# A change to a kernel

A Trainium2 kernel in raw Bass. Each change is traced through the code before it is run; then its result is given, and at the end why.

## The inputs

From the reference program:

~~~python
D_MODEL = 2048
BATCH = 1
SEQ = 256
DEPTH = 1
CHUNK = 64
Q_BLOCK = 128
ATTN_WIDTH = D_MODEL // 2
SSM_WIDTH = D_MODEL - ATTN_WIDTH
N_HEADS = 8
HEAD_DIM = ATTN_WIDTH // (2 * N_HEADS)
V_DIM = 2 * HEAD_DIM
ROT_DIM = HEAD_DIM // 4
ROPE_THETA = 500000.0
SSM_GROUP = 16
N_SSM_GROUPS = SSM_WIDTH // SSM_GROUP
SSM_STATE = 64
D_FF = 256 * ((8 * D_MODEL // 3 + 255) // 256)
IN_COLS = 3 * ATTN_WIDTH + SSM_WIDTH
N_MOD = 9
EPS = 1e-6
NEG_INF = -1e30
kernel_name = "hymba_diffattn_s5_macaron_block"
~~~

The reference program's inputs, by name, type and shape:

~~~text
x: float32 [1, 256, 2048]
c: float32 [1, 2048]
positions: int32 [1, 256]
w_ada: float32 [1, 2048, 18432]
b_ada: float32 [1, 18432]
ffn1_norm: float32 [1, 2048]
ffn1_w1: float32 [1, 2048, 5632]
ffn1_w3: float32 [1, 2048, 5632]
ffn1_w2: float32 [1, 5632, 2048]
mix_norm: float32 [1, 2048]
w_in: float32 [1, 2048, 4096]
q_norm: float32 [1, 64]
k_norm: float32 [1, 64]
lambda_q1: float32 [1, 64]
lambda_k1: float32 [1, 64]
lambda_q2: float32 [1, 64]
lambda_k2: float32 [1, 64]
attn_subln: float32 [1, 128]
ssm_a_re: float32 [1, 64, 64]
ssm_a_im: float32 [1, 64, 64]
ssm_log_dt: float32 [1, 64]
ssm_b_re: float32 [1, 64, 64, 16]
ssm_b_im: float32 [1, 64, 64, 16]
ssm_c_re: float32 [1, 64, 16, 64]
ssm_c_im: float32 [1, 64, 16, 64]
ssm_d: float32 [1, 64, 16]
w_glu: float32 [1, 1024, 1024]
b_glu: float32 [1, 1024]
ssm_out_norm: float32 [1, 1024]
w_out: float32 [1, 2048, 2048]
ffn2_norm: float32 [1, 2048]
ffn2_w1: float32 [1, 2048, 5632]
ffn2_w3: float32 [1, 2048, 5632]
ffn2_w2: float32 [1, 5632, 2048]
~~~

## The kernel

This version passes the check below. Parts that the changes do not touch are left out, as marked.

~~~python
from contextlib import ExitStack
import numpy as np
import concourse.bass as bass
from concourse import mybir
F32 = mybir.dt.float32
F32R = mybir.dt.float32r
I32 = mybir.dt.int32
ACT = mybir.ActivationFunctionType
ALU = mybir.AluOpType
AX = mybir.AxisListType
P = 128
D = 2048
T = 256
TT = T // P
KD = D // P
NB = 512
F = 5632
THIRDS = (4, 4, 3)
AW = 1024
SW = 1024
HEADS = 8
HD = 64
ROT = 16
GROUPS = 64
GC = 16
ST = 64
NT = GROUPS * ST // P
# ... lines 28 to 33 stand in the diff
TWO_PI = 2.0 * np.pi
C1 = 6.28125
C2 = float(np.float32(np.floor((TWO_PI - C1) * 2 ** 21) / 2 ** 21))
C3 = float(np.float32(TWO_PI - C1 - C2))
INV_FREQ = [float(v) for v in (np.float32(500000.0) ** (-np.arange(0, 16, 2, dtype=np.float32) / np.float32(16)))]
SIN_SCALE = float(np.nextafter(np.float32(TWO_PI), np.float32(0)))
FFN_QUADS = sum(8 * n + 4 * n for n in THIRDS)
Q_FFN1 = 0
Q_WIN = FFN_QUADS
Q_GLU = Q_WIN + 32
Q_OUT = Q_GLU + 4
Q_FFN2 = Q_OUT + 16
# ... lines 46 to 51 left out
T_H1 = 0
T_FFN1 = 8
T_H2 = T_FFN1 + 2 * sum(THIRDS)
T_U = T_H2 + 8
# ... lines 56 to 61 left out
T_AO = T_A2 + 2 * HEADS - A_FIRST
T_H3 = T_AO + 4
T_FFN2 = T_H3 + 8
# ... lines 65 to 75 left out
def build(nc, x, c, positions, w_ada, b_ada, ffn1_norm, ffn1_w1, ffn1_w3, ffn1_w2,
# ... lines 77 to 81 left out
    with ctx:
        def sb(name, shape, dt=F32):
            return ctx.enter_context(nc.sbuf_tensor(name, [P] + shape, dt))
        def overlay(first, *specs):
            with ExitStack() as s:
                if first:
                    s.enter_context(nc.sbuf_tensor(f"skip_{specs[0][0]}", [P, first // 4], F32))
                return [s.enter_context(nc.sbuf_tensor(n, [P] + shape, dt)) for n, shape, dt in specs]
        def sem(name):
            return ctx.enter_context(nc.semaphore(name))
        X = sb("X", [TT, D])
        raw = sb("raw", [4, 4, NB])
# ... lines 94 to 108 left out
        cond = sb("cond", [KD])
# ... lines 110 to 162 left out
            24 * K, ("sm", [2, 2, T], F32), ("pr", [2, 2, T], F32), ("aw", [2, T], F32), ("at", [2, T], F32))
        (o_sq,) = overlay(58 * K, ("o_sq", [2, P], F32))
        def ps(name, n):
            return ctx.enter_context(nc.psum_tensor(name, [P, n, NB], F32))
        acc_a = ps("acc_a", 2)
        acc_b = ps("acc_b", 2)
        tr = ps("tr", 2)
        misc = ps("misc", 2)
        pairs = [acc_a, acc_b]
        raw_landed = [sem(f"raw_landed{i}") for i in range(4)]
        ada_landed = [sem(f"ada_landed{i}") for i in range(2)]
        rounded = sem("rounded")
# ... lines 175 to 180 stand in the diff
        tr_written = sem("tr_written")
        tr_hi = sem("tr_hi")
        tr_free = sem("tr_free")
        gate_diag = sem("gate_diag")
        gate_bcast = sem("gate_bcast")
        gate_saved = sem("gate_saved")
        x_added = sem("x_added")
        small_in = sem("small_in")
        x_in = sem("x_in")
        out_done = sem("out_done")
        const_ready = sem("const_ready")
        cols_t = sem("cols_t")
# ... lines 193 to 202 left out
        cond_r = sem("cond_ready")
# ... lines 204 to 253 left out
        def cols512(v, k, n):
            return v[:, 4 * k:4 * k + 4, bass.ds(n * NB, NB)]
        def thirds(q0, j0, t0):
            blk = 0
            for n in THIRDS:
                yield blk, n, q0, q0 + 8 * n, j0, t0
                blk, q0, j0, t0 = blk + n, q0 + 12 * n, j0 + n + 2, t0 + 2 * n
# ... lines 261 to 268 left out
        def ada_up(layer, t, s, i):
            if layer == 1 and t == 0:
                return ADA_UP1[0] + s // 4, 2 * i, s % 4, s // 4, False
            if s < 4 and (layer == 1 or t == 0):
                return (ADA_UP1[t], i, s, 1, True) if layer == 1 else (ADA_UP2, i, s, 0, not isinstance(i, int))
# ... lines 274 to 278 left out
        def ada_done_up(layer, t, s, i):
            if layer == 1 and t == 0:
                if s == 4:
                    return [(ADA_UP1[0], 2 * i, 0)]
                if s == 0 and not isinstance(i, int):
                    return [(ADA_UP1[0] - 1, 2 * i, 1)]
            elif s == 4 and layer == 1:
                return [(ADA_UP1[t], i, 1)]
            elif s == 4 and t == 0:
                return [(ADA_UP2, i, 0)]
            return []
        def ada_done_down(layer, t, s):
            if layer == 1 and t == 0 and s == 0:
                return [(ADA_UP1[0] + 2 * THIRDS[0] - 1, 0, 1)]
            if layer == 1 and s in (4, 8, min(12, 4 * THIRDS[t] - 1)):
# ... lines 294 to 299 stand in the diff
            return small[:, 96 + 8 * (i % 2):104 + 8 * (i % 2)]
        def tile_steps(s):
            if s < FIRST_STEP:
                return []
            return range((s - FIRST_STEP) * NT // (32 - FIRST_STEP), (s + 1 - FIRST_STEP) * NT // (32 - FIRST_STEP))
        block = ctx.enter_context(nc.Block())
        @block.sync
        def _(sp):
# ... lines 308 to 324 stand in the diff
            col(c.rearrange("a (k p) -> (a k) p", p=P), 0, 16, 1)
            col(ssm_a_re[0].rearrange("(r g) p -> r (g p)", g=2), 0, 32, 0)
            col(ssm_a_im[0].rearrange("(r g) p -> r (g p)", g=2), 32, 32, 0)
            sp.dma_start(small[64:96, 24:26], ssm_log_dt[0].rearrange("(r g) -> r g", g=2)).then_inc(small_in, 16)
            col(ffn1_norm.rearrange("a (k p) -> (a k) p", p=P), 16, 16, 1)
            col(mix_norm.rearrange("a (k p) -> (a k) p", p=P), 32, 16, 1)
            col(ffn2_norm.rearrange("a (k p) -> (a k) p", p=P), 48, 16, 1)
            col(ssm_out_norm.rearrange("a (k p) -> (a k) p", p=P), 64, 8, 1)
            col(attn_subln, 72, 1, 1)
            ba = b_ada.rearrange("a (k p) -> (a k) p", p=P)
            col(ba[0:128], 0, 128, 2)
            col(ba[128:144], 0, 16, 3)
            for dst, src in ((bnat_re, ssm_b_re), (bnat_im, ssm_b_im)):
                bv = src[0].rearrange("(r g) p c -> (g p) r c", g=2)
                sp.dma_start(dst[:], bv).then_inc(small_in, 16)
            for dst, src in ((cnat_re, ssm_c_re), (cnat_im, ssm_c_im)):
                cv = src[0].rearrange("(j g) c p -> (g c) j p", g=8)
                for h in range(2):
                    sp.dma_start(dst[:, :, 64 * h:64 * h + 64], cv).then_inc(small_in, 16)
            sp.dma_start(X[:], x_v).then_inc(x_in, 16)
            looped(sp, ADA_FIRST, load_first_ada)
            def ffn(layer, q0, j0, t0, w1, w3, w2):
                for t, (blk, n, qu, qd, _, _) in enumerate(thirds(q0, j0, t0)):
                    def up(i):
                        for s in range(8):
                            load_quad(qu + s, 8 * i, cols512((w1, w3)[s // 4], s % 4, blk + i))
                            if layer == 2 and t == 0 and s == 0 and isinstance(i, int):
                                sp.wait_ge(x_added, XA_FFN2)
                            a = ada_up(layer, t, s, i)
                            if a:
                                load_ada(*a[:3])
                    looped(sp, n, up)
                    for s in range(4 * n):
                        load_quad(qd + s, 0, cols512(w2[:, 4 * blk:4 * (blk + n)], s % n, s // n))
                        a = ada_down(layer, t, s)
                        if a:
                            load_ada(*a[:3])
            ffn(1, Q_FFN1, J_FFN1, T_FFN1, w1a, w3a, w2a)
            for s in range(32):
                load_quad(Q_WIN + s, 0, cols512(win_v, s % 4, WIN_JOBS[s // 4]))
                if s == 4:
                    sp.wait_ge(tr_free, T_H2 + 8)
                    sp.dma_start(dskip[:], ssm_d.rearrange("a g c -> a (g c)").to_broadcast([P, SW]))\
                        .then_inc(mix_in, 16)
                    sp.dma_start(qkn[:, 0], q_norm.to_broadcast([P, HD])).then_inc(mix2_in, 16)
                    sp.dma_start(qkn[:, 1], k_norm.to_broadcast([P, HD])).then_inc(mix2_in, 16)
                    sp.wait_ge(gain_ones, 1)
                    for w, gain in enumerate((q_norm, k_norm)):
                        for p0 in (ROT, HD + ROT):
                            sp.dma_start(gain_col[p0:p0 + HD - ROT, w:w + 1],
                                         gain[:, ROT:HD].rearrange("a d -> d a")).then_inc(mix2_in, 16)
                    for i, v in enumerate((lambda_q1, lambda_k1, lambda_q2, lambda_k2)):
                        sp.dma_start(lamv[:, i], v.to_broadcast([P, HD])).then_inc(mix2_in, 16)
                    sp.dma_start(posi[:], positions.rearrange("a (t p) -> p (a t)", p=P),
                                 allow_slow_non_contiguous=True).then_inc(mix2_in, 16)
                    sp.dma_start(posr[:], positions.to_broadcast([P, T])).then_inc(mix2_in, 16)
            for s in range(4):
                load_quad(Q_GLU + s, 0, cols512(glu_v, s % 2, s // 2))
            sp.wait_ge(ysum_ready, 2)
            sp.dma_start(bglu_b[:], b_glu.to_broadcast([P, SW])).then_inc(mix2_in, 16)
            for s in range(16):
                load_quad(Q_OUT + s, 0, cols512(wout_v, 2 * (1 - s // 8) + s % 2, s // 2 % 4))
            ffn(2, Q_FFN2, J_FFN2, T_FFN2, w1b, w3b, w2b)
            for n in range(4):
                sp.wait_ge(x_added, XA_FFN2 + 16 + 2 * n + 2)
                sp.dma_start(out_v[:, :, n * NB:(n + 1) * NB], X[:, :, n * NB:(n + 1) * NB]).then_inc(out_done, 16)
            sp.wait_ge(out_done, 64)
        @block.scalar
        def _(act):
            def round_quad(q, di):
                act.wait_ge(raw_landed[q % 4], 16 * (ADA_FIRST + q // 4 + 1) + 4 * di)
                if q >= 2 or not isinstance(di, int):
                    act.wait_ge(quads_used, q - 1 + di)
                nc.scalar.activation(w_hi[:, q % 2], raw[:, q % 4], ACT.Copy).then_inc(rounded, 1)
            def save_mod(b, db):
                act.wait_ge(cols_reduced, b + db + 1)
                nc.scalar.activation(mod[:, bass.ds(4 * b + 4 * db, 4)], misc[:, 0, 0:4], ACT.Copy).then_inc(mod_saved, 1)
            def h_norm(base, x_ready_n):
                if x_ready_n:
                    act.wait_ge(x_added, x_ready_n)
                else:
                    act.wait_ge(x_in, 16)
                for t in range(TT):
                    nc.scalar.activation(xs[:, t], X[:, t], ACT.Square, accum_out=ssq[:, t:t + 1]).then_inc(ssum, 1)
            def hi_scaled(bank, m, hi, k0, scale, bias):
                act.wait_ge(tr_written, bank + 1)
                for kk in range(2):
                    k = 2 * m + kk
                    last = nc.scalar.activation(hi[:, k0 + k], tr[:, bank % 2, kk * T:(kk + 1) * T], ACT.Identity,
                                                bias=bias(k), scale=scale(k))
                last.then_inc(tr_hi, 1)
# ... lines 416 to 425 stand in the diff
                                     tr[:, b], ACT.Copy).then_inc(tr_hi, 1)
            def save_gate(gg, n):
                act.wait_ge(gate_bcast, gg + 1)
                nc.scalar.activation(gate[:, n * NB:(n + 1) * NB], misc[:, 1], ACT.Copy).then_inc(gate_saved, 1)
            def ffn(layer, q0, j0, t0):
                for t, (blk, n, qu, qd, jp, tb) in enumerate(thirds(q0, j0, t0)):
                    def silu(i):
                        act.wait_ge(quads_used, qu + 4 + 8 * i)
                        if jp or not isinstance(i, int):
                            act.wait_ge(job_read[1], jp + i)
                        nc.scalar.activation(s1[:], acc_a[:], ACT.Silu).then_inc(job_read[0], 1)
# ... lines 437 to 443 stand in the diff
                                    hi_gt((tb, 2 * i - 2), i - 1, b)
                            if s == 5:
                                silu(i)
                            for b, db, _ in ada_done_up(layer, t, s - 1, i):
                                save_mod(b, db)
                    looped(act, n, up)
                    for s in range(4 * n):
                        round_quad(qd + s, 0)
                        if s == 2:
                            for b in range(2):
                                hi_gt((tb, 2 * n - 2), n - 1, b)
                        for b, db, _ in ada_done_down(layer, t, s - 1):
                            save_mod(b, db)
                        if t == 0 and s % n == 1:
                            save_gate((0, 8)[layer - 1] + s // n, s // n)
                    for b, db, _ in ada_done_down(layer, t, 4 * n - 1):
                        save_mod(b, db)
            def save_proj(j):
                act.wait_ge(quads_used, Q_WIN + 4 * j + 4)
# ... lines 463 to 467 left out
            for i, (c0, n) in enumerate(((0, 96), (96, 73), (C_BADA, 128), (C_BADA + 128, 16))):
                act.wait_ge(cols_t, i + 1)
                nc.scalar.activation(cols[:, c0:c0 + n], tr[:, i % 2, 0:n], ACT.Copy).then_inc(cols_saved, 1)
                if i == 1:
                    act.wait_ge(cols_saved, 2)
                    nc.scalar.activation(cond[:], cols[:, C_COND:C_COND + 16], ACT.Silu).then_inc(cond_r, 1)
# ... lines 474 to 479 left out
            nc.scalar.activation(sc[:, 5], sc[:, 4], ACT.Abs).then_inc(act_c, 1)
            nc.scalar.activation(sc[:, 6], sc[:, 4], ACT.Sin, scale=-SIN_SCALE).then_inc(act_c, 1)
            act.wait_ge(act_c, 3)
            nc.scalar.activation(sc[:, 7], sc[:, 5], ACT.Sin, scale=-SIN_SCALE, bias=half_pi[:, 0:1])\
                .then_inc(act_c, 1)
            save_mod(1, 0)
            save_mod(2, 0)
            for i in range(8):
                act.wait_ge(cols_t, 4 + i + 1)
                dst = (bt_re, bt_im)[i // 4][:, 2 * (i % 4):2 * (i % 4) + 2].rearrange("p a b -> p (a b)")
                nc.scalar.activation(dst, tr[:, i % 2, 0:256], ACT.Copy).then_inc(cols_saved, 1)
# ... lines 491 to 504 stand in the diff
                ins.then_inc(act_c, 1)
            def phase_parts(r):
                kp, xx, yy = parts[r % 2]
                if r >= 2:
                    act.wait_ge(nf_ready, r - 1)
                step(nc.scalar.activation(kp[:], iota_t[:], ACT.Identity, scale=psi[:, r:r + 1], bias=magic[:, 0:1]))
                nc.scalar.activation(xx[:], iota_t[:], ACT.Copy, scale=psi_hi[:, r:r + 1])
                nc.scalar.activation(yy[:], iota_t[:], ACT.Copy, scale=psi_lo[:, r:r + 1])
                act.wait_ge(act_c, steps[0])
                nc.scalar.activation(kp[:], kp[:], ACT.Identity, bias=magic[:, 1:2]).then_inc(parts_ready, 1)
            def angles():
# ... lines 516 to 526 left out
                    act.wait_ge(cs_ready, r)
                if r == 3:
                    act.wait_ge(u_scaled, 1)
                if r >= 4:
                    act.wait_ge(prods, r - 3)
                step(nc.scalar.activation(ab[:], nf[:, r % 2], ACT.Abs))
                nc.scalar.activation(cs[r % 4][:, 1], nf[:, r % 2], ACT.Sin, scale=-SIN_SCALE)
                act.wait_ge(act_c, steps[0])
                nc.scalar.activation(cs[r % 4][:, 0], ab[:], ACT.Sin, scale=-SIN_SCALE, bias=half_pi[:, 0:1])\
                    .then_inc(cs_ready, 1)
            def gelu(hf):
                act.wait_ge(ysum_ready, hf + 1)
# ... lines 539 to 545 stand in the diff
                if s == 9:
                    for m in range(4):
                        copy_bank(T_U + m, ut[:, 2 * m:2 * m + 2].rearrange("p k t -> p (k t)"))
                if s == 0:
                    phase_parts(0)
                    phase_parts(1)
                if s == 1 or s == 2:
                    cos_sin(s - 1)
                    phase_parts(s + 1)
                if s == 7:
                    angles()
                for r in tile_steps(s - 1):
# ... lines 558 to 563 left out
            round_quad(Q_GLU + 1, 0)
# ... lines 565 to 580 left out
            round_quad(Q_GLU + 2, 0)
            save_gate(4, 0)
            round_quad(Q_GLU + 3, 0)
            sigmoid(0)
            round_quad(Q_OUT, 0)
# ... lines 586 to 593 left out
            round_quad(Q_OUT + 1, 0)
            sigmoid(1)
            def exps(i):
                act.wait_ge(mx_ready, i + 1)
                st = stat(i)
                for cc in range(2):
                    last = nc.scalar.activation(pr[:, i % 2, cc], sm[:, i % 2, cc], ACT.Exp, bias=st[:, cc:cc + 1],
                                                accum_out=st[:, 2 + cc:3 + cc])
                last.then_inc(p_ready, 1)
# ... lines 603 to 629 left out
            for s in range(8):
# ... lines 631 to 633 left out
                if s:
                    round_quad(Q_OUT + s + 1, 0)
                if steps:
                    attend(steps[1])
                if attention_steps(s) and attention_steps(s)[-1] == 2 * HEADS - 1:
                    output(2 * HEADS - 1)
            for m in range(4):
                bank = T_AO + m
                act.wait_ge(tr_written, bank + 1)
                nc.scalar.activation(h_hi[:, 2 * m:2 * m + 2].rearrange("p k t -> p (k t)"), tr[:, bank % 2], ACT.Copy,
                                     scale=small[:, 16:17]).then_inc(tr_hi, 1)
            for s in range(9, 16):
                round_quad(Q_OUT + s, 0)
# ... lines 647 to 653 stand in the diff
            chain = [0]
            rms = [0]
            added = [0]
            v = nc.vector
            def link(ins):
                chain[0] += 1
                ins.then_inc(dve_c, 1)
                dve.wait_ge(dve_c, chain[0])
            def split_quad(q, di):
                dve.wait_ge(rounded, q + 1 + di)
                if q >= 2 or not isinstance(di, int):
                    dve.wait_ge(quads_used, q - 1 + di)
                v.tensor_tensor(w_lo[:, q % 2], raw[:, q % 4], w_hi[:, q % 2].bitcast(F32), ALU.subtract)\
                    .then_inc(split, 1)
            def ada_quad(b, db, k, buf, strict=False):
                if b < ADA_FIRST:
                    src = raw[:, k]
                    dve.wait_ge(raw_landed[k], 16 * (b + 1))
# ... lines 672 to 686 stand in the diff
                dve.wait_ge(mod_saved, 12 * sub + 8)
                s0 = 48 * sub
                v.tensor_tensor(h_shift[:], mod[:, s0:s0 + 16], cols[:, C_BADA + s0:C_BADA + s0 + 16], ALU.add)
                link(v.tensor_tensor(gate_col[:], mod[:, s0 + 16:s0 + 32],
                                     cols[:, C_BADA + s0 + 16:C_BADA + s0 + 32], ALU.add))
                v.scalar_tensor_tensor(h_scale[:], gate_col[:], 1.0, cols[:, norm_c:norm_c + 16], ALU.add, ALU.mult)\
                    .then_inc(coef, 1)
                dve.wait_ge(coef, sub + 1)
            def inv_rms(ins):
                ins.then_inc(rms_in, 1)
                rms[0] += 1
                dve.wait_ge(rms_out, rms[0])
# ... lines 699 to 701 left out
                    dve.wait_ge(rms_out, rms[0])
                    v.tensor_scalar(dst[:, t], src[:, t], rstd[:, t:t + 1], None, ALU.mult).then_inc(xs_ready, 1)
            def lo_scaled(bank, m, hi, lo, k0, scale, bias, tmp):
                dve.wait_ge(tr_hi, hi_count(bank) + 1)
                for kk in range(2):
                    k = 2 * m + kk
                    ins = v.tensor_scalar(tmp[:, m % 2, kk * T:(kk + 1) * T], tr[:, bank % 2, kk * T:(kk + 1) * T],
                                          scale(k), bias(k), ALU.mult, ALU.add)
                link(ins)
                v.tensor_tensor(lo[:, k0 + 2 * m:k0 + 2 * m + 2].rearrange("p k t -> p (k t)"), tmp[:, m % 2],
                                hi[:, k0 + 2 * m:k0 + 2 * m + 2].rearrange("p k t -> p (k t)").bitcast(F32),
                                ALU.subtract).then_inc(tr_free, 1)
# ... lines 714 to 723 stand in the diff
                v.tensor_tensor(gt_lo[:, dst].rearrange("p k t -> p (k t)"), tr[:, b],
                                gt_hi[:, dst].rearrange("p k t -> p (k t)").bitcast(F32), ALU.subtract)\
                    .then_inc(tr_free, 1)
            def add_x(pair, pi, job_quads, n, gsem):
                dve.wait_ge(quads_used, job_quads)
                if gsem is not None:
                    dve.wait_ge(gate_saved, gsem)
                if added[0]:
                    dve.wait_ge(x_added, added[0])
                added[0] += TT
                for t in range(TT):
                    ins = v.tensor_tensor(g[:, t], pairs[pair][:, t], gate[:, n * NB:(n + 1) * NB], ALU.mult)
# ... lines 736 to 740 left out
            def gate_column(sub, factor):
                dve.wait_ge(mod_saved, 12 * sub + 12)
                s0 = 48 * sub + 32
                link(v.tensor_tensor(gate_col[:], mod[:, s0:s0 + 16], cols[:, C_BADA + s0:C_BADA + s0 + 16], ALU.add))
                v.tensor_scalar(gate_col[:], gate_col[:], factor, None, ALU.mult).then_inc(gate_cols, 1)
            def ffn(layer, q0, j0, t0):
                for t, (blk, n, qu, qd, jp, tb) in enumerate(thirds(q0, j0, t0)):
                    def hidden(i, m):
                        dve.wait_ge(quads_used, qu + 8 + 8 * m)
                        dve.wait_ge(job_read[0], jp + m + 1)
                        dve.wait_ge(tr_written, tb + 2 * m)
                        v.tensor_tensor(g[:], s1[:], acc_b[:], ALU.mult).then_inc(job_read[1], 1)
                    def up(i):
                        peeled = isinstance(i, int)
# ... lines 755 to 761 stand in the diff
                                    lo_gt((tb, 2 * i - 2), i - 1, b)
                            a = ada_up(layer, t, s, i)
                            if a:
                                ada_quad(*a)
                    looped(dve, n, up)
                    if t == 0:
                        gate_column(2 * (layer - 1), 0.5)
                    for s in range(4 * n):
                        if s == 1:
                            hidden(None, n - 1)
                        split_quad(qd + s, 0)
                        if s == 2:
# ... lines 774 to 790 left out
            dve.wait_ge(cond_r, 1)
# ... lines 792 to 839 left out
                    hp, hc = slice(64 * h, 64 * h + 64), slice(GC * h, GC * h + GC)
                    ins = v.tensor_tensor(bpad_im[hp, :, hc], prod1[hp], prod2[hp], ALU.add)
                ins.then_inc(b_pad, 1)
            def ssm_c():
                dve.wait_ge(const_ready, 2)
                for i in range(4):
                    dve.wait_ge(cols_t, 12 + i + 1)
                    dst = (c_re_t, c_im_t)[i // 2]
                    sgn = (1.0, -1.0)[i // 2]
                    src = tr[:, i % 2].rearrange("p (r g c) -> p r g c", g=2, c=GC)
                    for h in range(2):
                        hp, hc = slice(64 * h, 64 * h + 64), slice(GC * h, GC * h + GC)
# ... lines 852 to 873 stand in the diff
                dve.wait_ge(cs_ready, r + 1)
                bu = misc[:, r % 2].rearrange("p (a t) -> p a t", a=2)
                csr = cs[r % 4]
                if r:
                    dve.wait_ge(zin_ready, r)
                v.tensor_tensor(p1[:], csr, bu, ALU.mult)
                v.tensor_tensor(p2[:, 0], csr[:, 0], bu[:, 1], ALU.mult)
                v.tensor_tensor(p2[:, 1], csr[:, 1], bu[:, 0], ALU.mult).then_inc(bu_read, 1)
            def scan_input(r):
                dve.wait_ge(bu_read, r + 1)
                if r == 1:
                    dve.wait_ge(u_scaled, 1)
# ... lines 886 to 912 left out
            def prepare_attention():
# ... lines 914 to 929 left out
                v.tensor_copy(chunk_c[:], posi[:])
                link(v.tensor_copy(chunk_r[:], posr[:]))
                for t in range(TT):
                    ins = v.tensor_scalar(early_mask[:, t], chunk_r[:], chunk_c[:, t:t + 1], NEG, ALU.is_gt, ALU.mult)
                link(ins)
                v.tensor_tensor(lamv[:, 0], lamv[:, 0], lamv[:, 1], ALU.mult)
                link(v.tensor_tensor(lamv[:, 2], lamv[:, 2], lamv[:, 3], ALU.mult))
                v.tensor_reduce(small[:, 0:1], lamv[:, 0], AX.X, ALU.add)
                v.tensor_reduce(small[:, 1:2], lamv[:, 2], AX.X, ALU.add).then_inc(lam_in, 1)
                dve.wait_ge(lam_ex, 1)
                link(v.tensor_tensor(small[:, 4:5], small[:, 3:4], small[:, 2:3], ALU.subtract))
                link(v.tensor_scalar(small[:, 4:5], small[:, 4:5], LAM_INIT, None, ALU.subtract))
# ... lines 942 to 948 stand in the diff
                if s == FIRST_STEP:
                    dve.wait_ge(trig_ready, 1)
                    for w in range(2):
                        for e, (fn, half) in enumerate(((0, 0), (1, 1), (1, 0), (0, 1))):
                            ins = v.tensor_tensor(rope_g[:, w, e], cs_pos[:, fn],
                                                  qkn[:, w, 8 * half:8 * half + 8].unsqueeze(1).to_broadcast([P, TT, 8]),
                                                  ALU.mult)
                    link(ins)
                    turn(0)
                    scan_input(0)
                for r in tile_steps(s - 1):
# ... lines 960 to 967 left out
            split_quad(Q_GLU + 1, 0)
# ... lines 969 to 996 left out
            split_quad(Q_GLU + 2, 0)
            rotate(0, q_tok)
            sum_squares(1)
            split_quad(Q_GLU + 3, 0)
# ... lines 1001 to 1016 left out
            split_quad(Q_OUT, 0)
            split_quad(Q_OUT + 1, 0)
            glu_gate(0)
            def maxima(i):
# ... lines 1021 to 1024 left out
                for cc in range(2):
                    ins = v.scalar_tensor_tensor(sm[:, i % 2, cc], misc[:, i % 2, cc * T:(cc + 1) * T], HD ** -0.5,
# ... lines 1027 to 1055 left out
            for s in range(8):
# ... lines 1057 to 1059 left out
                if s:
                    split_quad(Q_OUT + s + 1, 0)
# ... lines 1062 to 1069 left out
                ins = v.tensor_tensor(av, av, small[:, 32 + 8 * t:40 + 8 * t].unsqueeze(2).to_broadcast([P, 8, P]),
                                      ALU.mult)
            ins.then_inc(ao_ready, 1)
            out_sum(3)
            for m in range(4):
                lo_scaled(T_AO + m, m, h_hi, h_lo, 0, lambda k: small[:, 16:17], lambda k: small[:, 20:21], ev_tmp)
            for s in range(9, 16):
                split_quad(Q_OUT + s, 0)
                if s % 2 == 0:
                    out_sum(s // 2 - 1)
            out_sum(7)
            split_quad(Q_FFN2, 0)
# ... lines 1082 to 1088 stand in the diff
            g_ = nc.gpsimd
            chain = [0]
            rms = [0]
            def link(ins):
                chain[0] += 1
                ins.then_inc(pool_c, 1)
                pool.wait_ge(pool_c, chain[0])
            def inv_rms(ready, n, dst, src, width):
                pool.wait_ge(ready, n)
                link(g_.tensor_scalar(dst, src, 1.0 / width, EPS, ALU.mult, ALU.add))
                g_.tensor_tensor(dst, dst, small[:, 64:64 + dst.shape[-1]], ALU.pow).then_inc(rms_out, 1)
            def h_norm(ss0, width):
                for t in range(TT):
                    inv_rms(ssum, ss0 + t + 1, rstd[:, t:t + 1], ssq[:, t:t + 1], width)
            def gate_groups(sub, first=0, end=4):
                pool.wait_ge(gate_cols, sub + 1)
                for n in range(first, end):
                    gg = 4 * sub + n
# ... lines 1107 to 1159 left out
        def _(pe):
            mm = nc.tensor.matmul
            def quad(q, di, hi, lo, k0, pair, start, stop, middle=None):
                pe.wait_ge(split, q + 1 + di)
                r = q % 2
                for kk in range(4):
                    if kk == 2 and middle:
                        middle()
                    for t in range(TT):
                        st, sp_ = start and kk == 0, stop and kk == 3
                        bank = pairs[pair][:, t]
                        lh, ll = hi[:, k0 + kk, t * P:(t + 1) * P], lo[:, k0 + kk, t * P:(t + 1) * P]
                        mm(bank, lh, w_hi[:, r, kk], start=st, stop=False)
                        mm(bank, lh, w_lo[:, r, kk], start=False, stop=False)
                        last = mm(bank, ll, w_hi[:, r, kk], start=False, stop=sp_)
                last.then_inc(quads_used, 1)
            def transposes(bank, dbank, b, src):
                if isinstance(dbank, int) and bank + dbank < 2:
                    pass
                else:
                    pe.wait_ge(tr_free, bank - 1 + dbank)
                for kk in range(2):
                    for t in range(TT):
                        last = nc.tensor.transpose(tr[:, b, kk * T + t * P:kk * T + (t + 1) * P], src(kk, t), ident[:])
                last.then_inc(tr_written, 1)
            def rows_to_cols(bank0, n, tok, xs_n, srcsem, first=0):
                pe.wait_ge(srcsem, xs_n)
                for m in range(first, n):
# ... lines 1188 to 1200 stand in the diff
                if gg:
                    pe.wait_ge(gate_saved, gg)
                mm(misc[:, 1], ones[:], diag[:], start=True, stop=True).then_inc(gate_bcast, 1)
            def ffn(layer, q0, j0, t0, xs_n):
                for t, (blk, n, qu, qd, jp, tb) in enumerate(thirds(q0, j0, t0)):
                    def hidden_t(m):
                        pe.wait_ge(job_read[1], jp + m + 1)
                        for b in range(2):
                            transposes(tb + b, 2 * m, b, lambda kk, tt: g[:, tt, (2 * b + kk) * P:(2 * b + kk + 1) * P])
                    def up(i):
                        peeled = isinstance(i, int)
                        for s in range(8):
                            if s % 4 == 0 and (jp or not peeled):
                                pe.wait_ge(job_read[s // 4], jp + i)
                            if t == 0 and peeled and s < 4:
                                pe.wait_ge(tr_free, t0 - 8 + 2 * s + 2)
                            quad(qu + s, 8 * i, h_hi, h_lo, 4 * (s % 4), s // 4, s % 4 == 0, s % 4 == 3)
                            if s == 0 and not peeled:
                                hidden_t(i - 1)
                            if t == 0 and peeled and s < 2:
# ... lines 1221 to 1224 left out
                    for s in range(4 * n):
# ... lines 1226 to 1231 left out
                            pe.wait_ge(tr_free, tb + 2 * n)
                        elif s == 0:
                            pe.wait_ge(tr_free, tb + 2 * n - 2)
                        quad(qd + s, 0, gt_hi, gt_lo, 4 * k, j % 2, k == 0, k == n - 1)
                        if s == 0:
                            hidden_t(n - 1)
                        for a in ada_done_down(layer, t, s):
                            reduce_ada(*a)
            pe.wait_ge(const_ready, 1)
            pe.wait_ge(small_in, SMALL_IN)
            pe.wait_ge(dt_spread, 1)
            for i, n in enumerate((96, 73, 128, 16)):
# ... lines 1244 to 1249 stand in the diff
                    pe.wait_ge(b_pad, 3)
                    for i in range(8):
                        pe.wait_ge(cols_saved, 4 + i - 1)
                        src = (bpad_re, bpad_im)[i // 4]
                        for kk in range(2):
                            m = 2 * (i % 4) + kk
                            last = nc.tensor.transpose(tr[:, i % 2, kk * P:(kk + 1) * P],
                                                       src[:, 4 * m:4 * m + 4].rearrange("p a b -> p (a b)"), ident[:])
                        last.then_inc(cols_t, 1)
                if b == 3:
                    for i in range(4):
                        if i < 2:
# ... lines 1262 to 1264 left out
                        for kk in range(4):
                            last = nc.tensor.transpose(tr[:, i % 2, kk * P:(kk + 1) * P],
                                                       (cnat_re, cnat_im)[i // 2][:, 4 * (i % 2) + kk], ident[:])
                        last.then_inc(cols_t, 1)
            pe.wait_ge(c_saved, 4)
            rows_to_cols(T_H1, 4, xs, 2, xs_ready)
            ffn(1, Q_FFN1, J_FFN1, T_FFN1, 2)
            rows_to_cols(T_H2, 4, xs, 4, xs_ready)
            def drive(r):
# ... lines 1274 to 1276 left out
                for e, bt in enumerate((bt_re, bt_im)):
                    last = mm(misc[:, r % 2, e * T:(e + 1) * T], bt[p0:p0 + 32, k], ut[p0:p0 + 32, k],
                              start=True, stop=True, tile_position=(p0, 0))
                last.then_inc(bu_ready, 1)
            def read_out(r):
# ... lines 1282 to 1284 left out
                for t in range(TT):
                    for e, ct in enumerate((c_re_t, c_im_t)):
                        last = mm(tr[:, t, 32 * (r % 16):32 * (r % 16) + 32], back[:, r % 2, e, 0, t * P:(t + 1) * P],
                                  ct[:, r], start=(e == 0), stop=(e == 1))
                last.then_inc(y_done, 1)
            for s in range(32):
# ... lines 1291 to 1293 left out
                if j == 0:
                    pe.wait_ge(tr_free, T_H2 + 2 * k + 2)
# ... lines 1296 to 1304 left out
                quad(Q_WIN + s, 0, h_hi, h_lo, 4 * k, j % 2, k == 0, k == 3, middle)
                if s < 2:
                    rows_to_cols(T_H2, 6 + 2 * s, xs, 4, xs_ready, 4 + 2 * s)
# ... lines 1308 to 1332 left out
            def scores(i):
# ... lines 1334 to 1336 left out
                for cc in range(2):
# ... lines 1338 to 1340 left out
                    mm(misc[:, i % 2, cc * T:(cc + 1) * T], qt[c0:c0 + HD, h, t * P:(t + 1) * P],
                       kt[c0:c0 + HD, h], start=True, stop=True, tile_position=(c0, 0))\
                        .then_inc((sc_half, sc_ready)[cc], 1)
            def heads_out(i):
                pe.wait_ge(at_ready, i + 1)
                for kk in range(2):
                    last = mm(tr[:, i % 2, T:T + P], at[:, i % 2, kk * P:(kk + 1) * P],
                              v_tok[:, kk, (i // 2) * P:(i // 2 + 1) * P], start=(kk == 0), stop=(kk == 1))
                last.then_inc(o_ready, 1)
            def attend(i):
# ... lines 1351 to 1354 left out
                for kk in range(2):
                    last = nc.tensor.transpose(tr[:, i % 2, kk * P:(kk + 1) * P], aw[:, i % 2, kk * P:(kk + 1) * P],
                                               ident[:])
                last.then_inc(tr_written, 1)
# ... lines 1359 to 1385 left out
            rows_to_cols(T_H3, 4, xs, 8, xs_ready)
            ffn(2, Q_FFN2, J_FFN2, T_FFN2, 8)
# ... lines 1388 to 1406 left out
~~~

## The check

Each version is built for the chip and then run in the instruction-level simulator with its race detector on. The run must end, and the outputs must be finite and agree with the reference within bounds. A version can fail by a data race, a semaphore race, a deadlock, NaN or inf, wrong values, a read of memory that it has not written, or a refusal by the build. The simulator fills memory that was never written with NaN and refuses most reads of bytes that still belong to an earlier tile.

## Change 1, to the kernel above

~~~diff
--- before.py
+++ after.py
@@ -28,6 +28,7 @@
 EPS = 1e-6
 LAM_INIT = 0.8 - 0.6
 ADA_FIRST = 8
+ADA_PE_FMA = 8 * ADA_FIRST
 NEG = -1e30
 MAGIC = 1.5 * 2.0 ** 23
 MAGIC16 = 1.5 * 2.0 ** 7
@@ -175,6 +176,7 @@
         split = sem("split")
         quads_used = sem("quads_used")
         job_read = [sem("job_a_read"), sem("job_b_read")]
+        ada_pe = sem("ada_pe")
         ada_fma = sem("ada_fma")
         cols_reduced = sem("cols_reduced")
         mod_saved = sem("mod_saved")
@@ -294,6 +296,7 @@
                 m = (s + 1) // 4 - 1
                 return [(ADA_DOWN1[t] + m, 0, m % 2)]
             return []
+        QUADS_IN_H = [{2: 0, 4: 1, 6: 2}, {6: 2}, {6: 2}]
         def attention_steps(s):
             return [A_FIRST + 2 * s, A_FIRST + 2 * s + 1] if A_FIRST + 2 * s < 2 * HEADS else []
         def stat(i):
@@ -308,17 +311,22 @@
             def load_quad(q, di, src):
                 if q >= 4 or not isinstance(di, int):
                     sp.wait_ge(split, q - 3 + di)
+                elif q < 2:
+                    sp.wait_ge(ada_pe, 2 * ADA_FIRST - 1 + q)
                 else:
-                    sp.wait_ge(ada_fma, 4 * (ADA_FIRST * 4 - 4 + q) + 4)
+                    sp.wait_ge(ada_fma, ADA_PE_FMA - 4 + 4 * (q - 2))
                 sp.dma_start(raw[:, q % 4], src).then_inc(raw_landed[q % 4], 16)
             def load_ada(b, db, k):
                 if 4 * b + k >= 4 * ADA_FIRST + 2 or not isinstance(db, int):
-                    sp.wait_ge(ada_fma, 4 * (4 * b + k) - 4 + 16 * db)
+                    sp.wait_ge(ada_fma, 4 * (4 * b + k) - 4 - ADA_PE_FMA + 16 * db)
                 sp.dma_start(ada[:, k % 2], cols512(ada_v, k, b + db)).then_inc(ada_landed[k % 2], 16)
             def load_first_ada(b):
                 for k in range(4):
                     if not isinstance(b, int):
-                        sp.wait_ge(ada_fma, 16 * b + 4 * k - 12)
+                        if k < 2:
+                            sp.wait_ge(ada_pe, 2 * b + k - 1)
+                        else:
+                            sp.wait_ge(ada_fma, 8 * b + 4 * k - 12)
                     sp.dma_start(raw[:, k], cols512(ada_v, k, b)).then_inc(raw_landed[k], 16)
             def col(src, r0, n, tile, width=P):
                 sp.dma_start(rows[r0:r0 + n, tile, 0:width], src).then_inc(small_in, 16)
@@ -416,10 +424,13 @@
             def hi_plain(bank, dst):
                 act.wait_ge(tr_written, bank + 1)
                 nc.scalar.activation(dst, tr[:, bank % 2], ACT.Copy).then_inc(tr_hi, 1)
-            def h_make(sub, bank0):
+            def h_make(sub, bank0, q0):
                 act.wait_ge(coef, sub + 1)
                 for m in range(8):
+                    if m in QUADS_IN_H[sub]:
+                        round_quad(q0 + QUADS_IN_H[sub][m], 0)
                     hi_scaled(bank0 + m, m, h_hi, 0, lambda k: h_scale[:, k:k + 1], lambda k: h_shift[:, k:k + 1])
+                round_quad(q0 + 3, 0)
             def hi_gt(bank, dk, b):
                 act.wait_ge(tr_written, bank[0] + b + 1 + bank[1])
                 nc.scalar.activation(gt_hi[:, bass.ds(4 * dk + 2 * b, 2)].rearrange("p k t -> p (k t)"),
@@ -437,7 +448,7 @@
                     def up(i):
                         peeled = isinstance(i, int)
                         for s in range(8):
-                            if not (t == 0 and peeled and s < 2):
+                            if not (t == 0 and peeled and s < 4):
                                 round_quad(qu + s, 8 * i)
                             if s == 2 and not peeled:
                                 for b in range(2):
@@ -491,14 +502,12 @@
             h_norm(0, 0)
             for b in range(3, ADA_FIRST):
                 save_mod(b, 0)
-            round_quad(Q_FFN1, 0)
-            round_quad(Q_FFN1 + 1, 0)
-            h_make(0, T_H1)
+            h_make(0, T_H1, Q_FFN1)
             ffn(1, Q_FFN1, J_FFN1, T_FFN1)
             round_quad(Q_WIN, 0)
             round_quad(Q_WIN + 1, 0)
             h_norm(1, 24)
-            h_make(1, T_H2)
+            h_make(1, T_H2, Q_WIN)
             steps = [5]
             def step(ins):
                 steps[0] += 1
@@ -539,7 +548,7 @@
                 yv = u_tok[:, :, hf * NB:(hf + 1) * NB]
                 nc.scalar.activation(yv, yv, ACT.Gelu_apprx_tanh).then_inc(yg_ready, 1)
             for s in range(33):
-                if s >= 2:
+                if s >= 4:
                     round_quad(Q_WIN + s, 0)
                 if s % 4 == 1 and s > 4:
                     save_proj(s // 4 - 1)
@@ -647,7 +656,7 @@
             round_quad(Q_FFN2, 0)
             round_quad(Q_FFN2 + 1, 0)
             h_norm(2, XA_FFN2)
-            h_make(2, T_H3)
+            h_make(2, T_H3, Q_FFN2)
             ffn(2, Q_FFN2, J_FFN2, T_FFN2)
         @block.vector
         def _(dve):
@@ -672,15 +681,17 @@
                 else:
                     src = ada[:, k % 2]
                     dve.wait_ge(ada_landed[k % 2], 16 * (2 * (b - ADA_FIRST) + k // 2 + 1) + 32 * db)
-                if k == 0 and b >= 2:
+                if k == (2 if b < ADA_FIRST else 0) and b >= 2:
                     dve.wait_ge(cols_reduced, b + db if strict else b - 1 + db)
+                first = 8 if b < ADA_FIRST else 0
+                before = 8 * b - first if b < ADA_FIRST else 16 * b - ADA_PE_FMA
                 for kk in range(4):
                     n = 4 * k + kk
                     dst, w, s = acc[:, buf, n % 2], src[:, kk], cond[:, n:n + 1]
-                    if n < 2:
+                    if n < first + 2:
                         ins = v.tensor_scalar(dst, w, s, None, ALU.mult)
                     else:
-                        dve.wait_ge(ada_fma, 16 * b + 16 * db + n - 1)
+                        dve.wait_ge(ada_fma, before + 16 * db + n - 1)
                         ins = v.scalar_tensor_tensor(dst, w, s, dst, ALU.mult, ALU.add)
                     ins.then_inc(ada_fma, 1)
             def coefficients(sub, norm_c):
@@ -714,10 +725,13 @@
             def lo_plain(bank, hi, lo):
                 dve.wait_ge(tr_hi, hi_count(bank) + 1)
                 v.tensor_tensor(lo, tr[:, bank % 2], hi.bitcast(F32), ALU.subtract).then_inc(tr_free, 1)
-            def h_make(bank0):
+            def h_make(sub, bank0, q0):
                 for m in range(8):
+                    if m in QUADS_IN_H[sub]:
+                        split_quad(q0 + QUADS_IN_H[sub][m], 0)
                     lo_scaled(bank0 + m, m, h_hi, h_lo, 0, lambda k: h_scale[:, k:k + 1],
                               lambda k: h_shift[:, k:k + 1], s1)
+                split_quad(q0 + 3, 0)
             def lo_gt(bank, dk, b):
                 dve.wait_ge(tr_hi, hi_count(bank[0]) + b + 1 + bank[1])
                 dst = bass.ds(4 * dk + 2 * b, 2)
@@ -755,7 +769,7 @@
                         for s in range(8):
                             if s == 1 and not peeled:
                                 hidden(i, i - 1)
-                            if not (t == 0 and peeled and s < 2):
+                            if not (t == 0 and peeled and s < 4):
                                 split_quad(qu + s, 8 * i)
                             if s == 2 and not peeled:
                                 for b in range(2):
@@ -852,22 +866,20 @@
                         ins = v.tensor_scalar(dst[hp, 16 * (i % 2):16 * (i % 2) + 16, hc], src[hp, :, h], sgn, None, ALU.mult)
                     ins.then_inc(c_saved, 1)
             for b in range(ADA_FIRST):
-                for k in range(4):
+                for k in range(2, 4):
                     ada_quad(b, 0, k, b % 2)
                 if b < 4:
                     (ssm_rates, ssm_f, ssm_b, ssm_c)[b]()
                 if b == 5:
                     h_norm(0, xs, X)
             coefficients(0, C_N1)
-            split_quad(Q_FFN1, 0)
-            split_quad(Q_FFN1 + 1, 0)
-            h_make(T_H1)
+            h_make(0, T_H1, Q_FFN1)
             ffn(1, Q_FFN1, J_FFN1, T_FFN1)
             split_quad(Q_WIN, 0)
             split_quad(Q_WIN + 1, 0)
             coefficients(1, C_N2)
             h_norm(2, xs, X)
-            h_make(T_H2)
+            h_make(1, T_H2, Q_WIN)
             gate_column(1, 1.0)
             def turn(r):
                 dve.wait_ge(bu_ready, r + 1)
@@ -942,7 +954,7 @@
                 link(v.tensor_scalar(small[:, 16:17], cols[:, C_SUBLN:C_SUBLN + 1], 1.0 - LAM_INIT, None, ALU.mult))
                 link(v.memset(small[:, 20:21], 0.0))
             for s in range(33):
-                if s >= 2:
+                if s >= 4:
                     split_quad(Q_WIN + s, 0)
                 if s == 6:
                     prepare_attention()
@@ -1082,7 +1094,7 @@
             split_quad(Q_FFN2 + 1, 0)
             coefficients(2, C_N3)
             h_norm(6, xs, X)
-            h_make(T_H3)
+            h_make(2, T_H3, Q_FFN2)
             ffn(2, Q_FFN2, J_FFN2, T_FFN2)
         @block.gpsimd
         def _(pool):
@@ -1188,13 +1200,24 @@
                     transposes(bank0 + m, 0, (bank0 + m) % 2,
                                lambda kk, t: tok[:, t, (2 * m + kk) * P:(2 * m + kk + 1) * P])
             def reduce_ada(b, db, buf):
-                pe.wait_ge(ada_fma, 16 * b + 16 + 16 * db)
                 if not (isinstance(db, int) and b + db == 0):
                     pe.wait_ge(mod_saved, b + db)
+                if b < ADA_FIRST:
+                    for k in range(2):
+                        pe.wait_ge(raw_landed[k], 16 * (b + 1))
+                        for kk in range(4):
+                            for j in range(4):
+                                last = mm(misc[:, 0, j:j + 1], raw[:, k, kk, j * P:(j + 1) * P],
+                                          cond[:, 4 * k + kk:4 * k + kk + 1], start=(k + kk + j == 0), stop=False)
+                        last.then_inc(ada_pe, 1)
+                    pe.wait_ge(ada_fma, 8 * b + 8)
+                else:
+                    pe.wait_ge(ada_fma, 16 * b + 16 - ADA_PE_FMA + 16 * db)
                 for j in range(4):
                     for e in range(2):
                         last = mm(misc[:, 0, j:j + 1], acc[:, buf, e, j * P:(j + 1) * P], ones[:, 0:1],
-                                  start=(e == 0), stop=(e == 1))
+                                  start=(e == 0 and b >= ADA_FIRST),
+                                  stop=(e == 1 and (j == 3 or b >= ADA_FIRST)))
                 last.then_inc(cols_reduced, 1)
             def spread_gate(gg):
                 pe.wait_ge(gate_diag, gg + 1)
@@ -1244,6 +1267,7 @@
                 if i >= 2:
                     pe.wait_ge(cols_saved, i - 1)
                 nc.tensor.transpose(tr[:, i % 2, 0:n], rows[0:n, i], ident[0:n, 0:n]).then_inc(cols_t, 1)
+            pe.wait_ge(cond_r, 1)
             for b in range(ADA_FIRST):
                 reduce_ada(b, 0, b % 2)
                 if b == 2:
~~~

### Trace

1. The diff in order.
 - `ADA_PE_FMA = 64`; new semaphore `ada_pe`; `QUADS_IN_H` gives quad positions inside `h_make` for each sub.
 - SP: `load_quad` for q < 4, `load_ada` and `load_first_ada` get new thresholds on `ada_pe` and `ada_fma`.
 - ACT: `h_make` takes `q0`, rounds quads inside its loop and quad 3 at its end. `up` skips s < 4 in the first trip; the win loop starts rounding at s = 4.
 - DVE: `ada_quad` starts its chain at n = 8 for b < 8; `h_make`, `up` and the win loop mirror ACT.
 - PE: `reduce_ada` for b < 8 multiplies `raw` slots 0 and 1 by `cond` into `misc[:, 0, 0:4]`, then adds `acc`; it now waits for `cond_r`.

2. New matmul operands. `raw[:, k, kk, j*P:(j+1)*P]` is a [128,128] F32 SBUF slice, `cond[:, n:n+1]` is [128,1] with n = 0..7, and the output is one PSUM column. DVE covers n = 8..15 because it runs only `for k in range(2, 4)`. Together they cover all 16 k blocks. `pe.wait_ge(cond_r, 1)` orders the read of `cond`.

3. Could `start` on only the first of the four columns spoil the sums? The first matmul (k = kk = j = 0) clears the written bits of the whole 2 KiB bank. Columns 1 to 3 then find clear bits and overwrite, and later matmuls add. The Trainium skill's PSUM page describes this idiom of one starting matmul with disjoint columns. The `acc` matmuls use start false for b < 8 and add. `pe.wait_ge(mod_saved, b + db)` now precedes the first matmul, so the ACT read of the former result is over. The sums hold.

4. Slot reuse in `load_first_ada`. PE makes 2 `ada_pe` increments per b. Overwriting `raw[:, k]`, k < 2, needs 2(b-1)+k+1 = 2b+k-1, the printed threshold. DVE makes 8 `ada_fma` increments per b. k = 2 needs 8(b-1)+4 = 8b-4, and 8b+8-12 is the same; k = 3 gives 8b. For `load_quad`, q = 0 waits for 15, which is b = 7, k = 0; q = 2 waits for 60 and q = 3 for 64. All match the last reader.

5. DVE chain. For b < 8, `before = 8b - 8`; at n = 10 the wait is 8b+1, which is the n = 8 write of the same `acc` half. For b = 8, `before = 64`; n = 2 waits for 65. The wait on `cols_reduced` sits at k = 2, the first `acc` write of the batch. These close.

6. Order in the preamble: does PE wait on anything that needs PE later? `cond_r` comes from ACT at i = 1, which needs `cols_t` 2, already issued. `reduce_ada(b)` needs `mod_saved` b, from the previous save on ACT. SP's load for b+1 needs `ada_pe` of b. DVE's `ssm_b` and `ssm_c` follow batches 2 and 3, whose loads do not depend on the B and C transposes after them. No cycle shows in the printed lines.

7. `h_make(0, T_H1, Q_FFN1)`, PE against ACT and DVE. ACT handles m = 0, 1, rounds quad 0, handles m = 2, 3, rounds quad 1, handles m = 4, 5, rounds quad 2, handles m = 6, 7, rounds quad 3. PE quad 0 needs `split` 1 and `tr_free` 2; both come by DVE m = 2. Rounding quad 2 needs `quads_used` 1, and rounding quad 3 needs `quads_used` 2, which PE quad 1 gives after `tr_free` 4 and `split` 2. PE's remaining transposes in `up` stand partly in left-out lines. Nothing printed blocks this pair.

8. The same quads on SP, which was not altered in `ffn`. Rounding quad 3 waits `raw_landed[3] >= 16 * (8 + 0 + 1)` = 144. The first adaptation batches give 8 · 16 = 128, so `load_quad(3, ...)` must have been issued. Its place is `up(0)`, s = 3, after the `load_ada` calls of s = 0, 1, 2.

9. Are those calls made? For layer 1, t = 0, `ada_up` returns `ADA_UP1[0] + s // 4, 2 * i, s % 4, ...` at every s. The value of `ADA_UP1[0]` is in a left-out line. It is a batch served from `ada`, for which `ada_quad` takes b >= ADA_FIRST, and the first such batch in the counts is 8 (`ada_landed` threshold 16 · (2 · (b - 8) + ...)). So s = 0 and 1 give indices 32 and 33, below 34, without a wait. s = 2 gives 34 and meets `sp.wait_ge(ada_fma, 4 * (4 * b + k) - 4 - ADA_PE_FMA + 16 * db)` = 136 - 4 - 64 = 68. A larger b only raises it.

10. Who brings `ada_fma` from 64 to 68? Only `ada_quad` increments it. The eight preamble batches end at 64. The next call is `ada_quad(*a)` in DVE's `up`, s = 0, inside `ffn(1, ...)`. DVE reaches it only after `h_make(0, T_H1, Q_FFN1)`, whose last line is `split_quad(q0 + 3, 0)`, waiting `rounded >= 4`.

11. The chain is closed: SP at s = 2 waits for `ada_fma` 68; DVE gives it only after splitting quad 3; that needs ACT's `round_quad(3, 0)`; ACT needs `raw_landed[3]` at 144; SP issues that load only at s = 3, behind its own wait. Each queue's wait is in program order, so no timing opens it. Formerly `h_make` followed only quads 0 and 1, whose loads precede the waiting `load_ada`, and DVE's `up` at s = 0 ran `ada_quad` before any split of quad 2 or 3.

12. Other subs, briefly. Sub 1 has plain win loads, with no adaptation load between them. In sub 2, SP waits `x_added` after the first load of layer 2; that value comes from `out_sum`, ahead of `h_make`, so the same shape does not arise there from that wait.

13. Weighing: the new PE accumulation and its slot counts are consistent. The hoisted quad 3 forms a cycle of SP, ACT and DVE at the start of the first FFN, on every schedule. No race or wrong value is met before it in the printed lines. The forecast is a deadlock.

Verdict before the run: it deadlocks (chance of passing: 4 in 100).

### Result

The version deadlocked.

~~~text
DeadlockException: Deadlock detected!
simulate(): machine quiescent with 52 timeline(s) still parked — deadlock:
  core 0 I-122: parked on SemWait { wait: SyncWait { sync_type: semaphore, id: 112, ant_name: Some("ada_fma"), wait_mode: sem_ge_imm, wait_value: Some(68), wait_reg: None }, receive_overhead_ns: 0 }
  core 0 I-1243: parked on SemWait { wait: SyncWait { sync_type: semaphore, id: 103, ant_name: Some("raw_landed3"), wait_mode: sem_ge_imm, wait_value: Some(144), wait_reg: None }, receive_overhead_ns: 4 }
  core 0 I-3462: parked on SemWait { wait: SyncWait { sync_type: semaphore, id: 106, ant_name: Some("rounded"), wait_mode: sem_ge_imm, wait_value: Some(4), wait_reg: None }, receive_overhead_ns: 11 }
  core 0 I-6938: parked on SemWait { wait: SyncWait { sync_type: semaphore, id: 138, ant_name: Some("gate_cols"), wait_mode: sem_ge_imm, wait_value: Some(1), wait_reg: None }, receive_overhead_ns: 35 }
[cut]
~~~

## Trying a fix

Step 11 holds: SP waits `ada_fma` 68, ACT `raw_landed3` 144, DVE `rounded` 4. SP must load quad 3 before the s = 2 `load_ada`. Step 12 missed that `ada_up` closes the same cycle for `ADA_UP2`, so both layers need it. The message is cut.

~~~diff
--- before.py
+++ after.py
@@ -356,5 +356,7 @@
                     def up(i):
                         for s in range(8):
-                            load_quad(qu + s, 8 * i, cols512((w1, w3)[s // 4], s % 4, blk + i))
+                            ahead = t == 0 and isinstance(i, int) and s in (2, 3)
+                            for sq in (((2, 3) if s == 2 else ()) if ahead else (s,)):
+                                load_quad(qu + sq, 8 * i, cols512((w1, w3)[sq // 4], sq % 4, blk + i))
                             if layer == 2 and t == 0 and s == 0 and isinstance(i, int):
                                 sp.wait_ge(x_added, XA_FFN2)
~~~

Quad 3 now waits only for `ada_fma` 64 in layer 1, and for `split` of `Q_FFN2` in layer 2. Both come before `h_make` ends, so DVE reaches the `ada_quad` that frees the slot. Each `raw` and `ada` slot keeps its own load order and count. The risk left is a fault behind the deadlock, in the new PSUM accumulation or in unprinted lines of the later phases; it looks moderate. Chance of passing: 83 in 100.

The patched version failed with a data race.

~~~text
RaceCondition: Single-core race (core 0)
READ(raw) without proper synchronization with prior op WRITE(raw) that updates raw_landed1 to 176, but this READ only waited on raw_landed1 >= 160. The prior op is SDMA packets on HWDGE queue of SP (qSPDynamicHW) engines 0,1,2,3,4,5,6,7,8,9,10,11,12,13,14,15 (#68 on engine 0).
Prior Instruction I-179 :  SP DMACopy out=[dt.float32@raw_set+2048:[[8192, 128], [512, 4], [1, 512]], R64[SP_bcreg0_lo:SP_bcreg0_hi]] in=[dt.float32@in_ffn1_w1_set:R[SP_tmp_177][[5632, 128], [720896, 4], [1, 512]], R64[SP_bcreg0_lo:SP_bcreg0_hi]] queue=qSPDynamicHW mode=Copy oob_is_err=True cce_op=AluOpType.bypass single_packet=False ant_dge_precooked=True  update:S[raw_landed1]+=16
[cut]
~~~

### A second try, on top of the first

The first fault is gone; one that it hid now shows. I-179 writes `raw` slot 1 and brings `raw_landed1` to 176 = 16 · 11: quad 9, loaded in the dynamic trips of `up`. The reader is cut. The earlier wait value 68 = 4 · (4b + 2) - 68 gives `ADA_UP1[0]` = 8, so `ada_done_up` at s = 0 of an unpeeled trip returns b = 7 with db = 2i. Change 1's `if b < ADA_FIRST:` in `reduce_ada` takes that for a first batch: PE reads `raw` slots 0 and 1, waiting only for 128. The 160 is likely known through `split`. The batch is b + db, so the branch and the `start` and `stop` flags must ask for an integer db too. Then the other branch waits for 64 + 16 · 2i, 96 at i = 1. `ada_quad` gets no b below 8 from `ada_up`.

~~~diff
--- before.py
+++ after.py
@@ -1205,5 +1205,6 @@
                 if not (isinstance(db, int) and b + db == 0):
                     pe.wait_ge(mod_saved, b + db)
-                if b < ADA_FIRST:
+                first = b < ADA_FIRST and isinstance(db, int)
+                if first:
                     for k in range(2):
                         pe.wait_ge(raw_landed[k], 16 * (b + 1))
@@ -1219,6 +1220,6 @@
                     for e in range(2):
                         last = mm(misc[:, 0, j:j + 1], acc[:, buf, e, j * P:(j + 1) * P], ones[:, 0:1],
-                                  start=(e == 0 and b >= ADA_FIRST),
-                                  stop=(e == 1 and (j == 3 or b >= ADA_FIRST)))
+                                  start=(e == 0 and not first),
+                                  stop=(e == 1 and (j == 3 or not first)))
                 last.then_inc(cols_reduced, 1)
             def spread_gate(gg):
~~~

The preamble passes db = 0 and keeps the new path. Batches of the dynamic trips read only `acc`, with `start` set, after batches 8 and 9 have brought `ada_fma` from 64 to 96, and they no longer add to `ada_pe`. No new semaphore or space is used. What remains is a wrong value or a fault in a later phase that the race hid; the printed counts close, so that risk is small. Chance of passing: 88 in 100.

The patched version passed the check.

The run confirms the two patches together. It does not prove the layer 2 half of the load order or either hunk alone, and the patched version was not run on a chip. The patch cures both faults and keeps the change whole. It gives up a little order: in the first trip of each layer the `load_ada` of s = 2 now stands behind quad 3's load. The second message cuts the reader, and the line by which PE calls `reduce_ada` inside the trips of `up` is left out. That this call is the reader rests on the printed `ada_done_up` and on the run that passed once it no longer read `raw`.

## Why change 1 failed

A wait holds every later instruction of its queue, so a load may not stand behind a wait that only its consumers' later work can meet. This comes from the code: plain semaphore thresholds in program order. Formerly `h_make` handled no quads, and quads 0 and 1 load before the blocking wait. A chip would hang too.

The second rule is also the code's: a batch is b + db, so b alone cannot tell which buffer holds it. Formerly `reduce_ada` took every batch from `acc`, with one threshold linear in b + db.

The trace in hindsight. The forecast of a deadlock was right, and steps 8 to 11 decided it. Step 9 inferred batch 8 because `ADA_UP1[0]` stands in a left-out line; the message confirms it.

Step 13 is false in "the new PE accumulation and its slot counts are consistent": they hold for the preamble's calls, not for the call with b = 7 and a loop-valued db. The sentence "The sums hold" in step 3 fails for the same call: there `acc` already carries all 16 blocks, and the products of `raw` with `cond` would be added to them. The deadlock hid this until the second run showed it. The patched version's `first` test removes it.

Step 12 cleared only the `x_added` wait. `ada_up` also gives layer 2 loads at s < 4, so the same cycle stands there by the code; no run showed it alone. The patched load order covers it.

To carry over. When consumers of a load are hoisted before a loop, check that the issuing queue's load does not stand behind a wait that only later work of those consumers can meet. When a branch tests a batch base, check calls that add a loop offset to it.
